# A change to a kernel

A Trainium2 kernel in raw Bass. Each change is traced through the code before it is run; then its result is given, and at the end why.

## The inputs

From the reference program:

~~~python
D_MODEL = 1024
BATCH = 1
SEQ = 512
DEPTH = 2
N_EVEN = (DEPTH + 1) // 2
N_ODD = DEPTH // 2
D_FF = 2816
MIX_WIDTH = D_MODEL
HALF = MIX_WIDTH // 2
CONV_WIDTH = 4
RG_WIDTH = HALF
RG_BLOCKS = 8
RG_BLK = RG_WIDTH // RG_BLOCKS
RG_C = 8.0
ML_HEADS = 4
ML_DH = HALF // ML_HEADS
ML_CHUNK = 64
ML_NORM_EPS = 1e-6
RK_WIDTH = HALF
RK_HEADS = 8
RK_DH = RK_WIDTH // RK_HEADS
RK_DECAY_LORA = 32
RK_A_LORA = 32
RK_G_LORA = 64
RK_NORM_EPS = 64e-5
GLA_HEADS = 4
GLA_DK = 64
GLA_DV = HALF // GLA_HEADS
GLA_GATE_LORA = 16
GLA_TAU = 16.0
GLA_CHUNK = 64
GLA_NORM_EPS = 1e-5
DEEPNORM_ALPHA = (2.0 * DEPTH) ** 0.25
DEEPNORM_BETA = (8.0 * DEPTH) ** -0.25
LN_EPS = 1e-5
EVEN_SIZES = (RG_WIDTH, RG_WIDTH, 2 * HALF, HALF, HALF, 2 * ML_HEADS)
EVEN_IN = sum(EVEN_SIZES)
RK_SIZES = (RK_WIDTH, RK_WIDTH, RK_WIDTH, RK_DECAY_LORA, RK_A_LORA, RK_G_LORA)
RK_IN = sum(RK_SIZES)
GLA_SIZES = (GLA_HEADS * GLA_DK, GLA_HEADS * GLA_DK, HALF, GLA_GATE_LORA, HALF)
GRID_W = 64
NA_KH = 8
def setup_inputs(seed=0):
    out = dict(first_inputs(seed))
    for name, value in second_inputs(seed + 1).items():
        if name != "x":
            out[name + "_2"] = value
    return out
def setup_inputs(seed=0):
    import zlib
    import numpy as np
    out = dict(_drawn_inputs(seed))
    spreads = {}
    factors = {'mem_norm_g_2': 2.716}
    for name, (base, spread) in spreads.items():
        noise = np.random.default_rng([zlib.crc32(name.encode()), seed]).standard_normal(out[name].shape)
        drawn = base * np.exp(spread * noise) if base else spread * noise
        out[name] = __import__('jax').numpy.asarray(drawn.astype(out[name].dtype))
    for name, factor in factors.items():
        out[name] = (out[name] * factor).astype(out[name].dtype)
    return out
~~~

## The kernel

This version passes the check below. Parts that the changes do not touch are left out, as marked.

~~~python
from contextlib import ExitStack, nullcontext
import numpy as np
import concourse.bass as bass
from concourse import mybir
from dataclasses import dataclass
F32 = mybir.dt.float32
F32R = mybir.dt.float32r
ALU = mybir.AluOpType
ACT = mybir.ActivationFunctionType
AX_X = mybir.AxisListType.X
P = 128
S = 512
D = 1024
KT = D // P
DEPTH = 2
DFF = 2816
FT = DFF // P
FH = FT // 2
# ... lines 19 to 22 left out
PRIME = 4
# ... lines 24 to 34 left out
class Signal:
    def __init__(self, sem, base=PRIME):
        self.sem, self.base = sem, base
    def at(self, n):
        return self.base + n
    def advance(self, n):
        self.base += n
# ... lines 42 to 62 left out
    at = 0
# ... lines 64 to 119 left out
    at, out = 0, {}
# ... lines 121 to 129 left out
        at = start[name]
# ... lines 131 to 163 left out
class Chain:
# ... lines 165 to 170 left out
    def wait(self, n=None):
        self.eng.wait_ge(self.sig.sem, self.sig.at(self.n if n is None else n))
# ... lines 173 to 192 left out
def program(nc, t):
# ... lines 194 to 196 left out
    ctx = ExitStack()
    with ctx:
        def sb(name, shape, dt=F32, scope=ctx):
            return scope.enter_context(nc.sbuf_tensor(name, shape, dt))
        signals = {}
        def signal(name):
            if name not in signals:
                signals[name] = Signal(ctx.enter_context(nc.semaphore(name)))
            return signals[name]
# ... lines 206 to 211 stand in the diff
        cols = sb("cols", [P, n_cols])
        stats = sb("stats", [P, 2, S])
        const_names = list(constants())
        consts = sb("consts", [P, 2, P])
        first_block = ExitStack()
        mixer_consts = sb("mixer_consts", [P, len(const_names) - 2, P], F32, first_block)
        two_banks = ctx.enter_context(nc.psum_tensor("banks01", [P, 2 * S], F32))
        bank = [two_banks[:, 0:S], two_banks[:, S:]]
# ... lines 220 to 223 left out
        raw_loaded = [ctx.enter_context(nc.semaphore(f"raw_loaded{s}")) for s in range(2)]
# ... lines 225 to 229 left out
        hi_ready, lo_ready, chunk_used = signal("hi_ready"), signal("lo_ready"), signal("chunk_used")
# ... lines 231 to 239 left out
        scaled, x_ready, split_ready = signal("scaled"), signal("x_ready"), signal("split_ready")
        act_ready, product_ready, rounded = signal("act_ready"), signal("product_ready"), signal("rounded")
        rest_ready, z_ready = signal("rest_ready"), signal("z_ready")
# ... lines 243 to 253 left out
        kv_values, kv_keys = signal("kv_values"), signal("kv_keys")
# ... lines 255 to 258 left out
        inverse_ready, upper_ready = signal("inverse_ready"), signal("upper_ready")
        columns_zero = signal("columns_zero")
        pool_zero, r_scaled = signal("pool_zero"), signal("r_scaled")
        conv_a, conv_b = signal("conv_a"), signal("conv_b")
        x_kept = nc.dram_tensor("x_kept", (P, KT, S), F32, kind="Internal").ap()
        x_stored = Signal(ctx.enter_context(nc.semaphore("x_stored")), 0)
# ... lines 265 to 270 stand in the diff
        def end_stage(**counts):
            for name, n in counts.items():
                signals[name].advance(n)
            stage_no[0] += 1
        def half(n0, i, u):
            return i + (n0 + u) // 2
        def fetch(sp, n0, i, u, size):
            c, s = i * 2 + (n0 + u), (n0 + u) % 2
            sp.wait_ge(lo_ready.sem, c + (PRIME - 1))
            sp.dma_start(raw[:, s, 0:size], t["weights"][c, :, 0:size]).then_inc(raw_loaded[s], 16)
        def split_hi(act, n0, i, u, size):
            c, s = i * 2 + (n0 + u), (n0 + u) % 2
            act.wait_ge(raw_loaded[s], (half(n0, i, u) + 1) * 16)
            act.wait_ge(chunk_used.sem, c + (PRIME - 1))
            act.activation(w_hi[:, s, 0:size], raw[:, s, 0:size], ACT.Copy).then_inc(hi_ready.sem, 1)
        def split_lo(dve, n0, i, u, size):
            c, s = i * 2 + (n0 + u), (n0 + u) % 2
            dve.wait_ge(hi_ready.sem, c + (PRIME + 1))
            dve.tensor_tensor(w_lo[:, s, 0:size], raw[:, s, 0:size], w_hi[:, s, 0:size].bitcast(F32),
                              ALU.subtract).then_inc(lo_ready.sem, 1)
        def for_chunks(eng, n, body, unroll=2, peel=2):
            turns = max(0, (n - peel) // unroll)
            if turns > 1:
                with eng.Fori(0, turns) as i:
                    for u in range(unroll):
                        body(i * (unroll // 2) + u // 2, u % 2)
            else:
                turns = 0
            for j in range(turns * unroll, n):
                body(j // 2, j % 2)
        def ahead(step, eng, n0, n, k):
            def body(i, u):
                if isinstance(i, int):
                    c = n0 + 2 * i + u + k
                    if c < n_chunks:
                        step(eng, c - c % 2, 0, c % 2, plan[c][1])
                else:
                    step(eng, n0 + k, i, u, plan[n0][1])
            return body
        def wide(g, k):
            return g[:, k:k + 4, :].rearrange("p a b -> p (a b)")
        def linear(pe, out, s, at, kts, hi, lo, first=True, last=True, group=True):
            wh, wl = (w_hi[:, s, :], w_lo[:, s, :]) if isinstance(s, int) else s
            for n, k in enumerate(kts):
                w = slice(at + n * P, at + n * P + P)
                pe.matmul(out, wh[:, w], hi(k), start=first and n == 0, stop=False, skip_group_check=not group)
                pe.matmul(out, wh[:, w], lo(k), start=False, stop=False, skip_group_check=not group)
                mm = pe.matmul(out, wl[:, w], hi(k), start=False, stop=last and n == len(kts) - 1,
                               skip_group_check=not group)
            return mm
# ... lines 321 to 329 left out
        def stage_block(joined=False):
# ... lines 331 to 336 left out
        with stage_block() as block:
            @block.sync
            def _(sp):
                for sig in (hi_ready, lo_ready, chunk_used):
                    sp.sem_inc(sig.sem, PRIME)
                sp.sem_inc(raw_loaded[0], 16)
# ... lines 343 to 367 left out
        HS = S // 2
        halves = (slice(0, HS), slice(HS, S))
# ... lines 370 to 496 left out
        def lead_counts():
# ... lines 498 to 500 left out
            counts = dict(lead_scaled=n, lead_shifted=n, x_ready=n, rounded=n, split_ready=n)
# ... lines 502 to 504 left out
        SHIFT = 4
        BEFORE = 6
# ... lines 507 to 511 left out
        def centre_vector(dve, n, scale, b, before=BEFORE, shift=SHIFT):
# ... lines 513 to 537 left out
        def half_stats(pe, nb, t):
# ... lines 539 to 542 left out
            pe.matmul(b[:, HS:S], const["mean_d"], nb.sq[:, 1, halves[t]], start=False, stop=True,
                      skip_group_check=True).then_inc(half_means[nb.p].sem, 1)
        def half_tiles(pe, nb, tiles, hi, lo, first, c=None):
# ... lines 546 to 578 left out
        def half_variance(dve, nb, t):
            var = half_var[nb.p]
            dve.wait_ge(var.sem, var.at(2 * t + 1))
            dve.tensor_tensor(stats[:, 0, halves[t]], bank[7 - t][:, HS:S], stats[:, 1, halves[t]],
                              ALU.subtract).then_inc(var.sem, 1)
# ... lines 584 to 589 left out
        def half_part_sum(pool, nb, t):
# ... lines 591 to 595 left out
            pool.tensor_tensor(acc, acc, X[:, KT - 2, halves[t]], ALU.add).then_inc(half_part[nb.p].sem, 1)
            pool.wait_ge(half_squared[nb.p].sem, half_squared[nb.p].at(2 * t + 1))
            pool.tensor_tensor(accq, accq, nb.sq[:, 0, halves[t]], ALU.add).then_inc(half_part[nb.p].sem, 1)
        def half_square(act, nb, t):
            act.wait_ge(half_means[nb.p].sem, half_means[nb.p].at(t + 1))
            act.activation(stats[:, 1, halves[t]], bank[7 - t][:, 0:HS], ACT.Square).then_inc(half_var[nb.p].sem, 1)
# ... lines 602 to 607 left out
        def sums_pool(pool, acc, accq, sq, n=KT - 1, shift=SHIFT):
            for k in range(1, shift):
                pool.wait_ge(z_ready.sem, z_ready.at(k + 1))
                pool.wait_ge(zsum_ready.sem, zsum_ready.at(k - 1))
                pool.tensor_tensor(acc, acc if k > 1 else X[:, 0, :], X[:, k, :], ALU.add).then_inc(zsum_ready.sem, 1)
            for k in range(1, n):
                pool.wait_ge(centred.sem, centred.at(k + 1))
                pool.wait_ge(part_ready.sem, part_ready.at(k - 1))
                pool.tensor_tensor(acc, acc if k > 1 else X[:, 0, :], X[:, k, :], ALU.add).then_inc(part_ready.sem, 1)
# ... lines 617 to 619 left out
        EARLY = dict(zsum_ready=SHIFT - 1, mean_ready=1, centred=KT - 2, square_ready=KT - 2, square_used=KT - 3,
                     part_ready=KT - 3, z_ready=KT - 2)
        LATE = dict(half_psum=2, half_shifted=2, half_centred=4, half_squared=4, half_part=4, half_means=2, half_var=4,
                    half_rstd=4)
        def swiglu(l, which):
            n0 = c_next[0]
            n1 = n0 + FT
            c_next[0] = n1 + 2 * KT
# ... lines 628 to 633 stand in the diff
                prod = sb(nm + "prod", [P, 2, S], F32, scope)
                acc, accq, sq = prod[:, 0, :], prod[:, 1, :], silu
                hi, lo = x_parts()
                joined = norm[0] is not None
                lead_tiles = 2 * KT if joined else KT
# ... lines 639 to 661 stand in the diff
                        def down(i, v, first=False):
                            for u in range(2):
                                s = (n1 + u) % 2
                                pe.wait_ge(lo_ready.sem, i * 4 + (PRIME + n1 + 2 * v + u + 1))
# ... lines 666 to 680 stand in the diff
                            for v in range(2):
                                down(i, v)
                        shift_tensor(pe, acc)
                        g, h = (lambda k: g_hi[:, k, :]), (lambda k: g_lo[:, k, :])
                        for v in range(2):
                            pe.wait_ge(lo_ready.sem, PRIME + c6 + v + 1)
                            pe.wait_ge(z_ready.sem, z_ready.at(BEFORE - 1 + v))
                            linear(pe, bank[4 + v][:, :], (c6 + v) % 2, 0, range(FH, FT), g, h, last=False, group=False)\
                                .then_inc(chunk_used.sem, 1)
                        half_tiles(pe, nb, [((c6 + v) % 2, 0, range(0, FH)) for v in range(2)], g, h, False, c6 + 2)
# ... lines 691 to 722 stand in the diff
                                for k in range(BEFORE):
                                    square_scalar(act, k, accq, sq)
                        act.preload_act_table_set(LOG_EXP)
                        square_half(act, nb, 0, 0)
                        early_hi(act, nb, n1 + 2 * KT, 0)
                        square_half(act, nb, 0, 1)
                    @block.vector
                    def _(dve):
                        split = ahead(split_lo, dve, n0, FT, 1)
                        def rest(i, u):
# ... lines 733 to 760 stand in the diff
                        half_shift(dve, nb)
                        split2(BEFORE, 1)
                        split2(BEFORE + 1, 0)
                        half_residual(dve, nb, 0, 0)
                        half_residual(dve, nb, 0, 1)
# ... lines 766 to 786 stand in the diff
            c = c0 + j
            return linear(pe, bank[i][:, :], c % 2, (v * KT + kts[0]) * P, kts, *x_parts(), first=first, last=not first,
                          group=False)
        def mixer_out(l, begun, rest, ready):
            n0 = c_next[0]
            n = KT // 2
            c_next[0] = n0 + n
            scope = ExitStack()
            with scope:
                nm = f"o{stage_no[0]}_"
                sq = sb(nm + "sq", [P, 2, S], F32, scope)
                sums = sb(nm + "sums", [P, 2, S], F32, scope)
# ... lines 799 to 802 left out
                early = tuple((early_his[:, v, :], early_los[:, v, :]) for v in range(2))
                acc, accq = sums[:, 0, :], sums[:, 1, :]
                hi, lo = x_parts()
                nb = Boundary(l, 1, 1.0 / ALPHA, (4, 5), (None, n0 + n - 1), acc, accq, sq, 1 - norm[0].p, early, n0, False)
                with stage_block(True) as block:
# ... lines 808 to 811 left out
                    def _(pe):
                        for j in range(n):
                            u = j % 2
                            s = (n0 + u) % 2
                            pe.wait_ge(lo_ready.sem, PRIME + n0 + j + 1)
# ... lines 817 to 822 left out
                            if j < begun:
                                part_of_output(pe, n0, 2 * j, rest, False).then_inc(psum_ready.sem, 1)
                                part_of_output(pe, n0, 2 * j + 1, rest, False).then_inc(chunk_used.sem, 1)
                            else:
                                linear(pe, bank[2 * u][:, :], s, 0, range(KT), hi, lo).then_inc(psum_ready.sem, 1)
# ... lines 828 to 832 left out
                    def _(act):
                        split = ahead(split_hi, act, n0, n, 1)
# ... lines 835 to 844 left out
                    def _(dve):
                        split = ahead(split_lo, dve, n0, n, 1)
# ... lines 847 to 893 left out
                def at(kb, *shape, rows=P):
                    n = int(np.prod(shape))
                    ap = arena[0:rows, kb * 256:kb * 256 + n]
                    return ap.rearrange("p (a b) -> p a b", b=shape[-1])
# ... lines 898 to 905 left out
        def even_project(n0, at, U, QK, O, VT, fr, rate, ucol):
# ... lines 907 to 913 left out
            hi, lo = x_parts()
# ... lines 915 to 917 left out
            with stage_block(True) as block:
# ... lines 919 to 965 left out
                def _(act):
                    ch = Chain(act, act_chain)
                    split = ahead(split_hi, act, n0, n, 1)
# ... lines 969 to 1160 left out
                    def sums(h):
                        pe.wait_ge(h_ready.sem, h_ready.at(h))
                        for st in range(ST):
                            pe.wait_ge(masked.sem, masked.at(ST * h + st + 1))
                            pe.matmul(bank[4][:, span(st)], VT[:, st, h * P:(h + 1) * P], W[h % 2][:, st, span(st)],
                                      start=st == 0, stop=st == ST - 1)
                            mm = pe.matmul(bank[5][:, span(st)], const["ones"], W[h % 2][:, st, span(st)],
                                           start=st == 0, stop=st == ST - 1)
                        mm.then_inc(attended.sem, 1)
# ... lines 1170 to 1339 left out
                def at(kb, *shape, rows=P):
                    n = int(np.prod(shape))
                    ap = arena[0:rows, int(kb * 256):int(kb * 256) + n]
                    return ap if len(shape) == 1 else ap.rearrange("p (a b) -> p a b", b=shape[1])
# ... lines 1344 to 1351 left out
        def gla(n0, at, RK, one_less, OG, lora, scan_reset):
            n = ODD_TILES // 2 - 2
            C, NB, H4 = 64, S // P, 4
            NC = S // C
# ... lines 1356 to 1625 left out
        def rwkv(n0, at, RK, one_less, OG, GO, lora, reset):
            C, NB = 64, S // P
            NC = S // C
# ... lines 1629 to 1665 left out
        def rwkv_features(n0, at, RK, one_less, KD, BI, BV, GO, last, masks, kappa, lora, reset):
            C = 64
# ... lines 1668 to 2565 left out
        def post_tiles(pe, nb, tiles, hi, lo, first, c=None, used=0):
# ... lines 2567 to 2618 left out
        FINISH = dict(square_ready=SPLIT, square_used=SPLIT - 1, z_ready=SPLIT)
# ... lines 2620 to 2703 left out
        def attend(l, Q, KM, VM, o_hi, o_lo, work, factor):
            NP, NG = KT // 2, 12
# ... lines 2706 to 3193 left out
                        def g_tile(g, n):
                            def tile(k):
                                if n == 0 and k == FT - 1:
                                    pe.wait_ge(rest_ready.sem, rest_ready.at(FT))
                                return g[:, k, :]
                            return tile
# ... lines 3200 to 3251 left out
                        def body(i, u, b):
                            split(i, u)
                            taps(i, u, b)
                            round_(i + u - 1, 1 - u)
# ... lines 3256 to 3319 left out
                        def body(i, u, at):
                            split(i, u)
                            factors(i, u, at)
                            product(i + u - 1, 1 - u)
                            outer(i, u, at)
# ... lines 3325 to 3346 left out
                        def body(i, u):
                            j = i * 2 + u
                            pool.wait_ge(rounded.sem, rounded.at(2 * KT + 1) + j)
                            pool.tensor_tensor(g_lo[:, j, :], prod[:, u, :], g_hi[:, j, :].bitcast(F32),
                                               ALU.subtract).then_inc(rest_ready.sem, 1)
# ... lines 3352 to 3396 left out
        at = 64 * (b % 2)
# ... lines 3398 to 3401 left out
    tile, first = np.arange(4), np.array([0, 8, 24, 32])
# ... lines 3403 to 3408 left out
        at = np.broadcast_to(kr - r + 7, seen.shape), np.where(seen, key - col + 15, 0)
# ... lines 3410 to 3448 left out
~~~

## The check

Each version is built for the chip and then run in the instruction-level simulator with its race detector on. The run must end, and the outputs must be finite and agree with the reference within bounds. A version can fail by a data race, a semaphore race, a deadlock, NaN or inf, wrong values, a read of memory that it has not written, or a refusal by the build. The simulator fills memory that was never written with NaN and refuses most reads of bytes that still belong to an earlier tile.

## Change 1, to the kernel above

~~~diff
--- before.py
+++ after.py
@@ -206,6 +206,8 @@
         raw = sb("raw", [P, 2, CHUNK])
         w_hi = sb("w_hi", [P, 2, CHUNK], F32R)
         w_lo = sb("w_lo", [P, 2, CHUNK], F32R)
+        with ExitStack() as same_place:
+            x_turned = sb("x_turned", [P, KT, S], F32R, same_place)
         X = sb("X", [P, KT, S])
         x_hi = sb("x_hi", [P, KT, S], F32R)
         x_lo = sb("x_lo", [P, KT, S], F32R)
@@ -265,6 +267,9 @@
         x_back = Signal(ctx.enter_context(nc.semaphore("x_back")), 0)
         gate_psum, branch_ready, o_rounded, o_ready = (signal(n) for n in ("gate_psum", "branch_ready", "o_rounded", "o_ready"))
         top_ready = signal("top_ready")
+        block_hi, block_lo, block_used, block_sums = (signal(n) for n in ("block_hi", "block_lo", "block_used", "block_sums"))
+        combined, first_copied = signal("combined"), signal("first_copied")
+        t_raw, t_rounded, t_low, t_rest = (signal(n) for n in ("t_raw", "t_rounded", "t_low", "t_rest"))
         bias_loaded = [Signal(ctx.enter_context(nc.semaphore(f"bias_loaded{n}")), 0) for n in range(2)]
         groups_loaded = [Signal(ctx.enter_context(nc.semaphore(f"groups_loaded{n}")), 0) for n in range(2)]
         stage_no = [0]
@@ -628,6 +633,8 @@
             scope = ExitStack()
             with scope:
                 nm = f"f{stage_no[0]}_"
+                with ExitStack() as same_place:
+                    g_plain = sb(nm + "g_plain", [P, 2 * FT, S], F32, same_place)
                 g_hi = sb(nm + "g_hi", [P, FT, S], F32R, scope)
                 g_lo = sb(nm + "g_lo", [P, FT, S], F32R, scope)
                 silu = sb(nm + "silu", [P, 2, S], F32, scope)
@@ -639,23 +646,102 @@
                 c6 = n1 + 2 * KT - 4
                 nb = Boundary(l, which, 0.5 / ALPHA, (4, 5), (c6 + 2, c6 + 3), acc, accq, sq, 1 - norm[0].p if joined else 0,
                               tuple((wide(g_hi, k), wide(g_lo, k)) for k in (FH, FH + 4)), c6 + 2, True)
+                h0, h1 = halves
+                S0, LATE = 3, 10
+                own, other = n0 % 2, 1 - n0 % 2
+                def block4(g, k):
+                    return g[:, k:k + 2, :].rearrange("p a b -> p (a b)").rearrange("p (k t) -> p k t", t=HS)
+                def weight_block(w, j, q):
+                    at = q % 4 * 512
+                    return w[:, other if q < 4 or isinstance(j, int) and j == FT - 1 else own, at:at + 512]
+                def raw_block(u, b):
+                    return raw[:, (n0 + u) % 2, 512 * b:512 * b + 512]
+                def sum_block(m):
+                    return g_plain[:, 18 + m, :]
+                def block_source(u, q):
+                    return (raw_block(u, 2), sum_block(1), sum_block(2), sum_block(0), raw_block(u, 3), raw_block(u, 1),
+                            sum_block(3))[q]
+                T1R, T2R, T3R, T4R = X[:, 0:4, h1], X[:, 4:8, h1], block4(g_plain, 14), X[:, 4:8, h0]
+                T_RAW = {1: T2R, 2: T3R, 3: T1R, 5: T4R}
+                T_HIGH = {1: block4(g_hi, 10), 2: block4(g_hi, 12), 3: x_turned[:, 0:4, h0], 5: block4(g_hi, 16)}
+                T_LOW = {1: x_turned[:, 4:8, h1], 2: block4(g_hi, 14), 3: x_turned[:, 0:4, h1], 5: x_turned[:, 4:8, h0]}
+                U1, U2, U3 = stats[:, 1, h0], stats[:, 0, h0], stats[:, 0, h1]
+                REGIONS = (0, 1, 2, 3, 0, 2, 3)
+                def region(u, r):
+                    return bank[4 * (1 - u) + r][:, 0:HS]
+                def whole_bank(j):
+                    return (0, 2, 4)[j]
+                def used_of(j, q):
+                    return block_used.at(-6 * S0 + q + 1) + j * 6
+                def combined_of(j, n):
+                    return combined.at(-5 * S0 + n) + j * 5
                 with stage_block(True) as block:
                     @block.sync
                     def _(sp):
-                        for_chunks(sp, FT, ahead(fetch, sp, n0, FT, 2))
-                        for_chunks(sp, 2 * KT, ahead(fetch, sp, n1, 2 * KT, 2))
+                        first = ahead(fetch, sp, n0, FT, 2)
+                        second = ahead(fetch, sp, n1, 2 * KT, 2)
+                        first(0, 0)
+                        first(0, 1)
+                        if joined:
+                            for t_ in range(2):
+                                sp.wait_ge(rounded.sem, rounded.at((t_ + 1) * KT))
+                                sp.dma_start(x_kept[:, :, halves[t_]], X[:, :, halves[t_]]).then_inc(x_stored.sem, 16)
+                        with sp.Fori(1, FT // 2 - 1) as i:
+                            for u in range(2):
+                                first(i, u)
+                        for u in range(2):
+                            first(FT // 2 - 1, u)
+                        second(0, 0)
+                        sp.wait_ge(block_used.sem, used_of(FT - 1, 5))
+                        sp.dma_start(X[:, :, :], x_kept if joined else t["x"]).then_inc(x_back.sem, 16)
+                        second(0, 1)
+                        with sp.Fori(1, KT - 1) as i:
+                            for u in range(2):
+                                second(i, u)
+                        for u in range(2):
+                            second(KT - 1, u)
                     @block.tensor
                     def _(pe):
                         def gate_up(i, u):
                             s, j = (n0 + u) % 2, i * 2 + u
                             pe.wait_ge(lo_ready.sem, j + (PRIME + n0 + 1))
                             pe.wait_ge(product_ready.sem, product_ready.at(-1) + j)
-                            linear(pe, bank[2 * u][:, :], s, 0, range(KT), hi, lo)
-                            linear(pe, bank[2 * u + 1][:, :], s, KT * P, range(KT), hi, lo)\
+                            linear(pe, bank[whole_bank(j)][:, :], s, 0, range(KT), hi, lo)
+                            linear(pe, bank[whole_bank(j) + 1][:, :], s, KT * P, range(KT), hi, lo)\
                                 .then_inc(chunk_used.sem, 1)
+                        def block_product(j, u, q):
+                            if q == 6:
+                                pe.wait_ge(lo_ready.sem, j + (PRIME + n0 + 1))
+                            else:
+                                pe.wait_ge(block_lo.sem, block_lo.at(-6 * S0 + q + 1) + j * 6)
+                            if q == 0:
+                                pe.wait_ge(product_ready.sem, product_ready.at(-1) + j)
+                            elif q >= 4:
+                                pe.wait_ge(combined.sem, combined_of(j, q - 3))
+                            wh, wl = weight_block(w_hi, j, q), weight_block(w_lo, j, q)
+                            out = region(u, REGIONS[q])
+                            for k in range(4):
+                                if q in T_RAW:
+                                    xh, xl = T_HIGH[q][:, k, :], T_LOW[q][:, k, :]
+                                else:
+                                    kt, h = {0: (k, h0), 4: (4 + k, h0), 6: (4 + k, h1)}[q]
+                                    xh, xl = x_hi[:, kt, h], x_lo[:, kt, h]
+                                w = slice(k * P, k * P + P)
+                                pe.matmul(out, wh[:, w], xh, start=k == 0 and q < 4, stop=False, skip_group_check=True)
+                                pe.matmul(out, wh[:, w], xl, start=False, stop=False, skip_group_check=True)
+                                mm = pe.matmul(out, wl[:, w], xh, start=False, stop=k == 3, skip_group_check=True)
+                            mm.then_inc((chunk_used if q == 6 else block_used).sem, 1)
+                        def blocks_of(j, u):
+                            for q in range(7):
+                                if j is S0:
+                                    if q in (1, 2):
+                                        pe.wait_ge(t_low.sem, t_low.at(q))
+                                    elif q in (3, 5):
+                                        pe.wait_ge(t_rest.sem, t_rest.at(q // 2))
+                                block_product(j, u, q)
                         def g_tile(g, first):
                             def tile(k):
-                                if first and k in (FH - 1, FT - 2, FT - 1):
+                                if first and k >= FH - 1:
                                     pe.wait_ge(rest_ready.sem, rest_ready.at(k + 1))
                                 return g[:, k, :]
                             return tile
@@ -666,15 +752,20 @@
                                 if u == 0:
                                     pe.wait_ge(z_ready.sem, z_ready.at(-1 + v) + i * 2)
                                 linear(pe, bank[4 + v][:, :], s, 0, range(FH * u, FH * u + FH), g_tile(g_hi, first),
-                                       g_tile(g_lo, first), first=u == 0, last=u == 1).then_inc(chunk_used.sem, 1)
+                                       g_tile(g_lo, False), first=u == 0, last=u == 1).then_inc(chunk_used.sem, 1)
                         if joined:
                             lead_tensor(pe, n0)
                         else:
                             whole_lead_tensor(pe, n0)
                             gate_up(0, 1)
-                        with pe.Fori(1, FT // 2) as i:
+                        gate_up(1, 0)
+                        blocks_of(S0, 1)
+                        with pe.Fori(2, FT // 2 - 1) as i:
                             for u in range(2):
-                                gate_up(i, u)
+                                blocks_of(i * 2 + u, u)
+                        for j in (FT - 2, FT - 1):
+                            blocks_of(j, j % 2)
+                        pe.wait_ge(product_ready.sem, product_ready.at(FT - 1))
                         down(0, 0, first=True)
                         down(0, 1)
                         with pe.Fori(1, BEFORE // 2) as i:
@@ -691,32 +782,125 @@
                     @block.scalar
                     def _(act):
                         split = ahead(split_hi, act, n0, FT, 1)
-                        def rest(i, u):
-                            j = i * 2 + u
+                        split2 = ahead(split_hi, act, n1, 2 * KT, 1)
+                        def silu_of(j, u):
                             act.wait_ge(chunk_used.sem, j + (PRIME + n0 + 1))
                             act.wait_ge(product_ready.sem, product_ready.at(-1) + j)
-                            act.activation(silu[:, u, :], bank[2 * u][:, :], ACT.Silu).then_inc(act_ready.sem, 1)
+                            act.activation(silu[:, u, :], bank[whole_bank(j)][:, :], ACT.Silu).then_inc(act_ready.sem, 1)
+                        def half_silu(j, u, t_):
+                            act.wait_ge(combined.sem, combined_of(j, 4 - t_))
+                            z = silu[:, u, halves[t_]]
+                            ins = act.activation(z, z, ACT.Silu)
+                            if t_ == 0:
+                                ins.then_inc(act_ready.sem, 1)
+                        def round_g(j, u):
                             act.wait_ge(product_ready.sem, product_ready.at(1) + j)
                             act.activation(g_hi[:, j, :], prod[:, u, :], ACT.Copy).then_inc(rounded.sem, 1)
-                        def body(i, u):
-                            split(i, u)
-                            rest(i, u)
+                        def late_round(j):
+                            act.wait_ge(product_ready.sem, product_ready.at(1) + j)
+                            if j < 18:
+                                act.wait_ge(block_used.sem, used_of(FT - 1, 1 if j < 12 else 2 if j < 16 else 5))
+                            else:
+                                act.wait_ge(lo_ready.sem, PRIME + n1)
+                            act.activation(g_hi[:, j, :], g_plain[:, FT + j, :], ACT.Copy).then_inc(rounded.sem, 1)
+                        def rest(i, u):
+                            silu_of(i * 2 + u, u)
+                            round_g(i * 2 + u, u)
+                        def block_high(j, u, q):
+                            if q in (0, 4, 5):
+                                act.wait_ge(raw_loaded[(n0 + u) % 2], half_loads(j, u))
+                            else:
+                                act.wait_ge(block_sums.sem, block_sums.at(-4 * S0 + (0, 2, 3, 1, 0, 0, 4)[q]) + j * 4)
+                            if j is S0:
+                                act.wait_ge(chunk_used.sem, PRIME + n0 + (2 if q < 4 else 3))
+                            elif isinstance(j, int) and j == FT - 1 and q >= 4:
+                                act.wait_ge(block_used.sem, used_of(j, q - 4))
+                            elif q == 6:
+                                act.wait_ge(chunk_used.sem, j + (PRIME + n0))
+                            else:
+                                act.wait_ge(block_used.sem, used_of(j - 1, q))
+                            act.activation(weight_block(w_hi, j, q), block_source(u, q), ACT.Copy)\
+                                .then_inc((hi_ready if q == 6 else block_hi).sem, 1)
+                        def half_loads(j, u):
+                            if isinstance(j, int):
+                                return ((n0 + j) // 2 + 1) * 16
+                            return (j - u) * 8 + ((n0 + u) // 2 + 1) * 16
+                        def copy_first(j, u):
+                            act.wait_ge(block_used.sem, used_of(j, 0))
+                            act.activation(U1, region(u, 0), ACT.Copy).then_inc(first_copied.sem, 1)
+                        def t_high(n, q):
+                            act.wait_ge(t_raw.sem, t_raw.at({1: 3, 2: 1, 3: 2, 5: 4}[q]))
+                            act.activation(T_HIGH[q], T_RAW[q], ACT.Copy).then_inc(t_rounded.sem, 1)
+                        def body(j, u, v, early):
+                            block_high(j + 1, v, 0)
+                            copy_first(j, u)
+                            if early:
+                                round_g(j - 1, v)
+                            for q in (1, 2, 3):
+                                block_high(j + 1, v, q)
+                            half_silu(j, u, 1)
+                            block_high(j + 1, v, 4)
+                            block_high(j + 1, v, 5)
+                            half_silu(j, u, 0)
+                            block_high(j + 1, v, 6)
                         if joined:
                             lead_scalar(act, n0)
-                            rest(0, 0)
-                            rest(0, 1)
+                            silu_of(0, 0)
+                            silu_of(1, 1)
+                            round_g(0, 0)
                         else:
                             whole_lead_scalar(act)
                             split(0, 0)
                             rest(0, 0)
-                            body(0, 1)
-                        with act.Fori(1, FT // 2 - 1) as i:
+                            split(0, 1)
+                            silu_of(1, 1)
+                        block_high(S0, 1, 0)
+                        round_g(1, 1)
+                        t_high(1, 2)
+                        t_high(2, 1)
+                        block_high(S0, 1, 1)
+                        t_high(3, 3)
+                        block_high(S0, 1, 2)
+                        block_high(S0, 1, 3)
+                        t_high(4, 5)
+                        silu_of(2, 0)
+                        for q in (4, 5, 6):
+                            block_high(S0, 1, q)
+                        body(S0, 1, 0, True)
+                        with act.Fori(2, LATE // 2) as i:
                             for u in range(2):
-                                body(i, u)
-                        for u in range(2):
-                            body(FT // 2 - 1, u)
-                        split2 = ahead(split_hi, act, n1, 2 * KT, 1)
-                        for_chunks(act, 2 * BEFORE, split2, peel=0)
+                                body(i * 2 + u, u, 1 - u, True)
+                        body(LATE, 0, 1, True)
+                        body(LATE + 1, 1, 0, False)
+                        with act.Fori(LATE // 2 + 1, FT // 2 - 1) as i:
+                            for u in range(2):
+                                body(i * 2 + u, u, 1 - u, False)
+                        j = FT - 2
+                        block_high(j + 1, 1, 0)
+                        copy_first(j, 0)
+                        for q in (1, 2, 3):
+                            block_high(j + 1, 1, q)
+                        half_silu(j, 0, 1)
+                        half_silu(j, 0, 0)
+                        block_high(j + 1, 1, 4)
+                        copy_first(j + 1, 1)
+                        block_high(j + 1, 1, 5)
+                        block_high(j + 1, 1, 6)
+                        split(FT // 2 - 1, 1)
+                        late_round(10)
+                        late_round(11)
+                        half_silu(FT - 1, 1, 1)
+                        late_round(12)
+                        late_round(13)
+                        half_silu(FT - 1, 1, 0)
+                        late_round(14)
+                        split2(0, 0)
+                        for j in range(15, FT):
+                            late_round(j)
+                        split2(0, 1)
+                        with act.Fori(1, BEFORE) as i:
+                            for u in range(2):
+                                split2(i, u)
                         for j in range(2 * BEFORE, 2 * KT - 1):
                             split2(j // 2, j % 2)
                             if j == 2 * BEFORE:
@@ -733,28 +917,109 @@
                             j = i * 2 + u
                             dve.wait_ge(act_ready.sem, act_ready.at(1) + j)
                             dve.wait_ge(rest_ready.sem, rest_ready.at(-1) + j)
-                            dve.tensor_tensor(prod[:, u, :], silu[:, u, :], bank[2 * u + 1][:, :],
+                            dve.tensor_tensor(prod[:, u, :], silu[:, u, :], bank[whole_bank(j) + 1][:, :],
                                               ALU.mult).then_inc(product_ready.sem, 1)
-                        def body(i, u):
-                            split(i, u)
-                            rest(i, u)
+                        def block_low(j, u, q):
+                            if q == 6:
+                                dve.wait_ge(hi_ready.sem, j + (PRIME + n0 + 1))
+                            else:
+                                dve.wait_ge(block_hi.sem, block_hi.at(-6 * S0 + q + 1) + j * 6)
+                            dve.tensor_tensor(weight_block(w_lo, j, q), block_source(u, q), weight_block(w_hi, j, q).bitcast(F32),
+                                              ALU.subtract).then_inc((lo_ready if q == 6 else block_lo).sem, 1)
+                        def combine(j, u, q, g):
+                            if q == 1:
+                                dve.wait_ge(block_used.sem, used_of(j, 1))
+                                dve.wait_ge(first_copied.sem, first_copied.at(1 - S0) + j)
+                                dve.tensor_tensor(U2, U1, region(u, 1), ALU.add).then_inc(combined.sem, 1)
+                            elif q == 2:
+                                dve.wait_ge(block_used.sem, used_of(j, 2))
+                                dve.wait_ge(combined.sem, combined_of(j, 1))
+                                dve.tensor_tensor(U3, U2, region(u, 2), ALU.add).then_inc(combined.sem, 1)
+                            elif q == 3:
+                                dve.wait_ge(block_used.sem, used_of(j, 3))
+                                dve.wait_ge(combined.sem, combined_of(j, 2))
+                                dve.tensor_tensor(silu[:, u, h1], U3, region(u, 3), ALU.add).then_inc(combined.sem, 1)
+                            elif q == 5:
+                                dve.wait_ge(block_used.sem, used_of(j, 5))
+                                dve.tensor_tensor(silu[:, u, h0], U2, region(u, 2), ALU.add).then_inc(combined.sem, 1)
+                            elif q == 6:
+                                dve.wait_ge(chunk_used.sem, j + (PRIME + n0 + 1))
+                                if g is None:
+                                    dve.wait_ge(rest_ready.sem, rest_ready.at(-1) + j)
+                                out = prod[:, u, :] if g is None else g
+                                dve.tensor_tensor(out[:, h1], U2, region(u, 3), ALU.add).then_inc(combined.sem, 1)
+                                dve.wait_ge(act_ready.sem, act_ready.at(1) + j)
+                                dve.tensor_tensor(out[:, h0], silu[:, u, h0], region(u, 0), ALU.mult)
+                                dve.wait_ge(combined.sem, combined_of(j, 5))
+                                dve.tensor_tensor(out[:, h1], silu[:, u, h1], out[:, h1], ALU.mult).then_inc(product_ready.sem, 1)
+                        def body(j, u, v, early):
+                            g = None if early else g_plain[:, FT + j, :]
+                            for q in range(7):
+                                combine(j, u, q, g)
+                                block_low(j + 1, v, q)
+                        def t_split(n, q):
+                            dve.wait_ge(t_rounded.sem, t_rounded.at(n))
+                            dve.tensor_tensor(T_LOW[q], T_RAW[q], T_HIGH[q].bitcast(F32), ALU.subtract).then_inc(t_low.sem, 1)
                         if joined:
                             lead_vector(dve, n0)
-                            rest(0, 0)
-                            rest(0, 1)
                         else:
                             whole_lead_vector(dve)
-                            body(0, 0)
-                            body(0, 1)
-                        with dve.Fori(1, FT // 2 - 1) as i:
+                            split(0, 0)
+                            rest(0, 0)
+                            split(0, 1)
+                        dve.wait_ge(split_ready.sem, split_ready.at(lead_tiles))
+                        dve.wait_ge(chunk_used.sem, PRIME + n0 + 2)
+                        dve.tensor_tensor(T3R, T2R, T1R, ALU.subtract).then_inc(t_raw.sem, 1)
+                        if joined:
+                            rest(0, 0)
+                        rest(0, 1)
+                        if joined:
+                            dve.wait_ge(x_stored.sem, x_stored.at(32))
+                        dve.tensor_tensor(T1R, T1R, X[:, 0:4, h0], ALU.subtract).then_inc(t_raw.sem, 1)
+                        dve.wait_ge(t_raw.sem, t_raw.at(2))
+                        dve.tensor_tensor(T2R, T2R, T1R, ALU.subtract).then_inc(t_raw.sem, 1)
+                        dve.wait_ge(t_raw.sem, t_raw.at(3))
+                        dve.tensor_tensor(T4R, T4R, T2R, ALU.subtract).then_inc(t_raw.sem, 1)
+                        block_low(S0, 1, 0)
+                        t_split(2, 1)
+                        block_low(S0, 1, 1)
+                        t_split(1, 2)
+                        block_low(S0, 1, 2)
+                        block_low(S0, 1, 3)
+                        rest(1, 0)
+                        for q in (4, 5, 6):
+                            block_low(S0, 1, q)
+                        body(S0, 1, 0, True)
+                        with dve.Fori(2, LATE // 2) as i:
                             for u in range(2):
-                                body(i, u)
-                        for u in range(2):
-                            body(FT // 2 - 1, u)
+                                body(i * 2 + u, u, 1 - u, True)
+                        body(LATE, 0, 1, False)
+                        body(LATE + 1, 1, 0, False)
+                        with dve.Fori(LATE // 2 + 1, FT // 2 - 1) as i:
+                            for u in range(2):
+                                body(i * 2 + u, u, 1 - u, False)
+                        j = FT - 2
+                        for q in range(7):
+                            combine(j, 0, q, g_plain[:, FT + j, :])
+                            if q < 4:
+                                block_low(j + 1, 1, q)
+                        j = FT - 1
+                        last = g_plain[:, FT + j, :]
+                        block_low(j, 1, 4)
+                        combine(j, 1, 1, last)
+                        block_low(j, 1, 5)
+                        combine(j, 1, 2, last)
+                        block_low(j, 1, 6)
+                        combine(j, 1, 3, last)
+                        split(FT // 2 - 1, 1)
+                        combine(j, 1, 5, last)
+                        combine(j, 1, 6, last)
                         split2 = ahead(split_lo, dve, n1, 2 * KT, 1)
                         for n in range(BEFORE):
                             split2(n, 0)
                             split2(n, 1)
+                            if n == 0:
+                                dve.wait_ge(x_back.sem, x_back.at(16))
                             dve.wait_ge(chunk_used.sem, PRIME + n1 + 2 * n + 2)
                             centre_vector(dve, n, 0.5 / ALPHA, bank[4 + n % 2])
                         split2(BEFORE, 0)
@@ -766,21 +1031,80 @@
                         early_lo(dve, nb, n1 + 2 * KT, 0)
                     @block.gpsimd
                     def _(pool):
-                        def body(i, u):
-                            j = i * 2 + u
+                        def low_g(j, u):
                             pool.wait_ge(rounded.sem, rounded.at(lead_tiles + 1) + j)
                             pool.tensor_tensor(g_lo[:, j, :], prod[:, u, :], g_hi[:, j, :].bitcast(F32),
                                                ALU.subtract).then_inc(rest_ready.sem, 1)
+                        def late_low(j):
+                            pool.wait_ge(rounded.sem, rounded.at(lead_tiles + 1) + j)
+                            pool.tensor_tensor(g_lo[:, j, :], g_plain[:, FT + j, :], g_hi[:, j, :].bitcast(F32),
+                                               ALU.subtract).then_inc(rest_ready.sem, 1)
+                        def sums(j, u, ms):
+                            a, s1, s2, s3, s4 = raw_block(u, 2), *(sum_block(m) for m in range(4))
+                            for m in ms:
+                                if m == 0:
+                                    if isinstance(j, int):
+                                        pool.wait_ge(raw_loaded[(n0 + u) % 2], ((n0 + j) // 2 + 1) * 16)
+                                    else:
+                                        pool.wait_ge(raw_loaded[(n0 + u) % 2], (j - u) * 8 + ((n0 + u) // 2 + 1) * 16)
+                                    if j is S0:
+                                        pool.wait_ge(chunk_used.sem, PRIME + n0 + 2)
+                                    else:
+                                        pool.wait_ge(block_lo.sem, block_lo.at(-6 * S0 + 4) + (j - 1) * 6)
+                                    ins = pool.tensor_tensor(s1, raw_block(u, 0), raw_block(u, 1), ALU.add)
+                                elif m == 1:
+                                    pool.wait_ge(block_sums.sem, block_sums.at(-4 * S0 + 1) + j * 4)
+                                    ins = pool.tensor_tensor(s2, s1, a, ALU.subtract)
+                                elif m == 2:
+                                    ins = pool.tensor_tensor(s3, a, raw_block(u, 0), ALU.subtract)
+                                else:
+                                    pool.wait_ge(block_sums.sem, block_sums.at(-4 * S0 + 2) + j * 4)
+                                    if j is not S0:
+                                        pool.wait_ge(lo_ready.sem, j + (PRIME + n0))
+                                    ins = pool.tensor_tensor(s4, raw_block(u, 3), s2, ALU.subtract)
+                                ins.then_inc(block_sums.sem, 1)
+                        def t_split(n, q):
+                            pool.wait_ge(t_raw.sem, t_raw.at(4))
+                            pool.wait_ge(t_rounded.sem, t_rounded.at(n))
+                            pool.tensor_tensor(T_LOW[q], T_RAW[q], T_HIGH[q].bitcast(F32), ALU.subtract).then_inc(t_rest.sem, 1)
+                        def body(j, u, v, early):
+                            sums(j + 1, v, (3,))
+                            if early:
+                                low_g(j - 1, v)
+                            sums(j + 2, u, (0, 1, 2))
                         if joined:
                             lead_pool(pool)
                         else:
                             whole_lead_pool(pool)
-                        for_chunks(pool, FT, body)
+                        sums(S0, 1, (0, 1, 2))
+                        low_g(0, 0)
+                        sums(S0, 1, (3,))
+                        low_g(1, 1)
+                        t_split(3, 3)
+                        t_split(4, 5)
+                        sums(S0 + 1, 0, (0, 1, 2))
+                        body(S0, 1, 0, True)
+                        with pool.Fori(2, LATE // 2) as i:
+                            for u in range(2):
+                                body(i * 2 + u, u, 1 - u, True)
+                        body(LATE, 0, 1, True)
+                        body(LATE + 1, 1, 0, False)
+                        with pool.Fori(LATE // 2 + 1, FT // 2 - 1) as i:
+                            for u in range(2):
+                                body(i * 2 + u, u, 1 - u, False)
+                        sums(FT - 1, 1, (3,))
+                        for j in range(LATE, FT):
+                            late_low(j)
                         sums_pool(pool, acc, accq, sq, KT - 2)
                         half_part_sum(pool, nb, 0)
             counts = lead_counts()
             counts["rounded"] += FT
-            end_stage(act_ready=FT, product_ready=FT, rest_ready=FT, **counts, **EARLY)
+            n = FT - S0
+            end_stage(act_ready=FT, product_ready=FT, rest_ready=FT, block_hi=6 * n, block_lo=6 * n, block_used=6 * n,
+                      block_sums=4 * n, combined=5 * n, first_copied=n, t_raw=4, t_rounded=4, t_low=2, t_rest=2, **counts, **EARLY)
+            if joined:
+                x_stored.advance(32)
+            x_back.advance(16)
             norm[0] = nb
         def part_of_output(pe, c0, i, kts, first):
             j, v = divmod(i, 2)
~~~

### Trace

1. Hunks in order.
- `x_turned`, F32R [P,KT,S], opened and closed just before `X`.
- Ten new signals.
- `g_plain`, F32 [P,2·FT,S], opened and closed just before `g_hi` and `g_lo`.
- `swiglu` helpers: views, `U1..U3` in `stats`, `REGIONS`, and a local `LATE`.
- Sync: `x_kept` stores and the `x_back` reload of `X`.
- PE: `whole_bank`, seven half-size block products for chunks 3 to 21, `g_tile` waits.
- ACT: block rounding, copy of the first product, half Silus, late rounding.
- DVE: T terms, low parts, `combine`.
- Pool: weight sums, low parts.
- End counts.

2. Is the algebra right? With A11=raw2, A12=raw3, A21=raw0, A22=raw1, the sums are s1=A21+A22, s2=s1-A11, s3=A11-A21, s4=A12-s2. T1=B12-B11, T2=B22-T1, T3=B22-B12, and `T4R`=B21-T2, the negated T4. Blocks q0..q6 are A11·B11, s2·T2, s3·T3, s1·T1, A12·B21, A22·T4', s4·B22. `REGIONS` adds q4 to q0, q5 to q2, q6 to q3. `combine` gives U2=P(q0)+P(q1) and U3=U2+P(q2). Gate h1 is U3+P(q3), gate h0 is U2+region 2, up h1 is U2+region 3, up h0 is region 0. All four agree with the seven-product scheme.

3. Aliases. `g_plain[:, FT+j]` is `g_lo[j]`, and `g_plain[:, 18+m]` is `g_hi[18+m]`. T3R is `g_hi[14:16]`, and T_HIGH uses `g_hi` 10-13 and 16-17. Are they overwritten too soon? `late_round` waits `used_of(FT-1, 1)` for 10-11, q 2 for 12-15, q 5 for 16-17, and `lo_ready` PRIME+n1 for 18-21, after the low part of the last s4. Early rounds touch only tiles 0-9. Closed.

4. The T terms in X. T3R is written first and leaves X alone. In a joined stage DVE then waits `x_stored.at(32)`, the total of both stores, before changing T1R. T2R waits `t_raw.at(2)` and T4R waits at(3), so each same-engine read has a semaphore, as the Trainium skill's VectorE page requires. `t_high(3,3)` overwrites B11 after `t_raw.at(2)`. Pool overwrites T1R only after `t_raw.at(4)`. `t_split(2,1)` replaces T2R after T4R has been issued, though `t_rounded.at(2)` follows only `t_raw.at(3)` and does not cover T4R's read. PE waits `t_low` 1, 2 before q1, q2 and `t_rest` 1, 2 before q3, q5. Each matches its order of increments.

5. PSUM. Whole tiles use banks 0/1, 2/3, 4/5. j=3 (u=1) uses banks 0-3 after `product_ready.at(2)`, so products 0 and 1 are done. j=4 uses 4-7 after at(3), so product 2 is done. A middle j=12 waits at(11), so product 10 is done with those banks. Does an accumulating q collide with a reader? q4 waits combined 1, which follows `first_copied` and the read of region 1. q5 waits combined 2, the read of region 2. q6 waits combined 3, the read of region 3. Regions are separate banks. `start` at q<4, k=0 clears that bank only, and q≥4 adds on set bits as the skill's PSUM page states. `down` reaches banks 4 and 5 after `product_ready.at(21)`, so chunk 20 is finished.

6. Weight slots. q0..3 fill `other`, q4..6 fill `own`. j=3: q<4 waits for two chunks used, q≥4 for three. Middle: `used_of(j-1,q)`, or `chunk_used` for q6. j=21: q4, 5, 6 reuse blocks 0, 1, 2 of `other` after `used_of(21,0/1/2)`. That leaves `own` for chunk n1, whose split waits for chunk 20 used. Chunk n1+1 waits for chunk 21 used.

7. Raw loads, sums and symbolic counts. For i, u=1, v=0, `block_high(2i+2,0)` waits 16(i+1)+(n0//2+1)·16, the load of chunk n0+2i+2. u=0, v=1 gives 16i+((n0+1)//2+1)·16, also right. Pool writes s1..s3 of j after `block_lo` of j-1 reaches four, past their readers q1, q2, q3. It writes s4 after `lo_ready` of j-1. ACT's tuple (0,2,3,1,0,0,4) matches the order s1, s2, s3, s4. Raw is reloaded only after q6's low part, which follows s4 and thus every earlier Pool read.

8. U1 has one copy: can ACT overwrite it before DVE reads it? `copy_first(j)` follows `half_silu(j-1,..,0)`, which waited combined 4 of j-1, past the read. At the tail, `copy_first(21)` follows `half_silu(20,0,0)`. U2 and U3 are reused in DVE order, with combined waits before their reads.

9. Two instructions on ACT and DVE have no increment: `half_silu` with t_=1 and the h0 product. Each is followed on the same strict-FIFO engine by a signalled instruction of equal shape. The last h1 product also waits `combined_of(j,5)` for the sum it reads. DVE's read of both Silu halves waits `act_ready` after the second. This closes on the in-order queue; the PSUM page calls an engine-attached increment a completion signal, and neither carrier is a nop.

10. A cycle? Start: ACT issues silu 0, silu 1, round 0, high(3,0), round 1, the T rounds, then silu 2. In a joined stage DVE issues T3R, products 0 and 1, the other T terms, lows 0-3, product 2. Pool issues sums, low 0, s4, low 1, T rest. Every wait looks backwards. In body j, high 4 needs PE q4, which needs combined 1; DVE supplies it before asking for low 4. `half_silu(j,u,0)` precedes high 6, and DVE needs it in combine 6 while low 6 comes later. At the tail, DVE does low 4 then combine 1, low 5 then combine 2, low 6 then combine 3. PE q4..q6 need exactly these. Chunk n1's low part precedes combine 5 and does not depend on it.

11. Late products skip the `rest_ready` wait, so do tiles 8 and 9 of `g_lo` reach `down` unordered? Pool issues `low_g(9)` in `body(LATE)`, before sums(12), and later PE blocks depend on that sum. Also `g_tile` waits `rest_ready.at(11)` at k=10 and at(k+1) beyond. The first pass touches k=0..9 only after chunk 21's blocks. Closed.

12. X returns. Sync waits `used_of(21,5)`; q6 reads only `x_hi` and `x_lo`. DVE waits `x_back.at(16)` before the first `centre_vector`. The stores precede the load through DVE's `x_stored` wait. For an unjoined stage, that X equals `t["x"]` rests on left-out lead lines. Chunk n1+2's fetch comes before this DMA and needs only chunk n1's low part, already provided.

13. Counts: 19 chunks give 6, 6, 6, 4, 5 and 1 increments each. T gives 4, 4, 2, 2. All equal `end_stage`, and x_stored moves 32. j=3: `block_lo.at(-18+q+1)+18` is at(q+1). The PRIME increments of the new signals fall in left-out lines, as do those of `product_ready`, so nothing is inferred there. The local `LATE` hides a dict that the printed `swiglu` lines do not use. The aliases open at the place of the tensors that follow and need no more peak bytes than those.

14. No fault follows from the printed lines. The riskiest access is the in-place T chain in X, closed by `dve.wait_ge(x_stored.sem, x_stored.at(32))` and the `t_raw` waits, with the reload gated by `used_of(FT-1, 5)`. What remains is unseen priming and the first lead's X. The forecast is a pass.

Verdict before the run: it passes the check (chance of passing: 82 in 100).

### Result

The version passed the check. It also gave the right result on a Trainium2 chip.

## Why change 1 passed

A near version failed with a data race:

~~~text
PsumBankConflict: PSUM bank conflict (core 0): Activation READ(bank2) and the earlier PE WRITE(bank2) both use PSUM bank 2, partitions 0-31, and nothing orders them: the earlier instruction is PE instruction #168 and engine Activation is only synchronized with PE instructions through #156.
Prior Instruction I-442 :  PE Matmult out=[dt.float32@bank2_set+256:[[512, 128], [1, 256]]] in=[dt.float32r@f0_g_hi_set+5888:[[11264, 128], [1, 256]], dt.float32r@w_lo_set+2944:[[4096, 128], [1, 128]]] start_tensor_calc=False stop_tensor_calc=True tile_size=(128, 128) tile_position=(0, 0)  update:S[block_used]++1
[cut]
~~~

From that version to this one:

~~~diff
--- before.py
+++ after.py
@@ -669,5 +669,7 @@
                 REGIONS = (0, 1, 2, 3, 0, 2, 3)
                 def region(u, r):
-                    return bank[2 * u + r // 2][:, halves[r % 2]]
+                    return bank[4 * (1 - u) + r][:, 0:HS]
+                def whole_bank(j):
+                    return (0, 2, 4)[j]
                 def used_of(j, q):
                     return block_used.at(-6 * S0 + q + 1) + j * 6
@@ -705,6 +707,6 @@
                             pe.wait_ge(lo_ready.sem, j + (PRIME + n0 + 1))
                             pe.wait_ge(product_ready.sem, product_ready.at(-1) + j)
-                            linear(pe, bank[2 * u][:, :], s, 0, range(KT), hi, lo)
-                            linear(pe, bank[2 * u + 1][:, :], s, KT * P, range(KT), hi, lo)\
+                            linear(pe, bank[whole_bank(j)][:, :], s, 0, range(KT), hi, lo)
+                            linear(pe, bank[whole_bank(j) + 1][:, :], s, KT * P, range(KT), hi, lo)\
                                 .then_inc(chunk_used.sem, 1)
                         def block_product(j, u, q):
@@ -764,4 +766,5 @@
                         for j in (FT - 2, FT - 1):
                             blocks_of(j, j % 2)
+                        pe.wait_ge(product_ready.sem, product_ready.at(FT - 1))
                         down(0, 0, first=True)
                         down(0, 1)
@@ -784,5 +787,5 @@
                             act.wait_ge(chunk_used.sem, j + (PRIME + n0 + 1))
                             act.wait_ge(product_ready.sem, product_ready.at(-1) + j)
-                            act.activation(silu[:, u, :], bank[2 * u][:, :], ACT.Silu).then_inc(act_ready.sem, 1)
+                            act.activation(silu[:, u, :], bank[whole_bank(j)][:, :], ACT.Silu).then_inc(act_ready.sem, 1)
                         def half_silu(j, u, t_):
                             act.wait_ge(combined.sem, combined_of(j, 4 - t_))
@@ -915,5 +918,5 @@
                             dve.wait_ge(act_ready.sem, act_ready.at(1) + j)
                             dve.wait_ge(rest_ready.sem, rest_ready.at(-1) + j)
-                            dve.tensor_tensor(prod[:, u, :], silu[:, u, :], bank[2 * u + 1][:, :],
+                            dve.tensor_tensor(prod[:, u, :], silu[:, u, :], bank[whole_bank(j) + 1][:, :],
                                               ALU.mult).then_inc(product_ready.sem, 1)
                         def block_low(j, u, q):
~~~

The easiest break is one PSUM bank shared by a reader and TensorE. ACT's `copy_first` waits only `used_of(j, 0)`, then reads region 0 while PE may already run product q1.

The near version had `bank[2 * u + r // 2][:, halves[r % 2]]`, so for u=1 regions 0 and 1 were the two halves of bank 2. The message fits: the PE write is at `bank2_set+256` with `w_lo_set+2944` (slot 1, block 1, k=3) and `g_hi_set+5888` (tile 11, second half), which is q1's last matmul. It is #168, and Activation is synchronised through #156, exactly the 12 matmuls of q1 earlier. The Activation operand is not printed; `copy_first` is the likely reader.

`bank[4 * (1 - u) + r][:, 0:HS]` gives each region its own bank. Where products accumulate into a region already read (q4 to q6), `combined_of(j, q - 3)` orders the read first.

Chunks now alternate between banks 0-3 and 4-7, so `whole_bank` puts chunks 0, 1, 2 in banks 0/1, 2/3, 4/5. Chunk 20 uses 4-7, and `down` writes banks 4 and 5, so chunk 20's reads must come first. On `product_ready` chunk 21 waits only for 20 products, and `product_ready.at(FT - 1)` states the order directly. The waits of chunk 21's q4 to q6 on `combined` already imply it through the in-order VectorE queue, because DVE issues those sums after chunk 20's product. No run shows either without its line (not run).

The deciding rule, that two engines may not touch one bank and quadrant unordered even at different columns, comes from the message and the skill's PSUM page.

The trace in hindsight. The forecast was right. Step 5 decided it: it placed each region in its own bank, traced q4, q5, q6 to combined 1, 2, 3, and found that `product_ready.at(21)` frees chunk 20's banks before `down`. It did not name the unordered pair, `copy_first` against q1, that separate banks make harmless, and step 14 ranked the T chain in `X` as riskier. Steps 12 and 13 left the unjoined lead's `X` and the priming of the new signals to left-out lines; the pass shows that neither failed the check. The placement of `x_turned` and `g_plain` over the following tensors was assumed from the scopes.

To carry over. When a matmul output is split into pieces read while later pieces are computed, map each piece to its PSUM bank and check every reader against TensorE's next writes by bank and quadrant, not by columns; then recheck the stages before and after that reuse those banks.
